# A change to a kernel

A Trainium2 kernel in Tile. Each change is traced through the code before it is run; then its result is given, and at the end why.

## The inputs

From the reference program:

~~~python
D_MODEL = 1024
BATCH = 1
SEQ = 512
DEPTH = 2
N_GROUPS = 4
GROUP_WIDTH = D_MODEL // N_GROUPS
D_MIX = N_GROUPS * GROUP_WIDTH
N_HEADS = 4
HEAD_DIM = GROUP_WIDTH // N_HEADS
CHUNK = 128
RET_CHUNK = 128
Q_BLOCK = 128
MLA_Q_LORA = D_MODEL // 4
MLA_KV_LORA = D_MODEL // 8
MLA_NOPE = HEAD_DIM
MLA_ROPE = HEAD_DIM // 2
MLA_V = HEAD_DIM
ROPE_BASE = 10000.0
D_FF = 4 * D_MODEL
EPS = 1e-6
IN_SPLIT_SIZES = (
    2 * GROUP_WIDTH,
    GROUP_WIDTH, GROUP_WIDTH, GROUP_WIDTH, GROUP_WIDTH,
    GROUP_WIDTH, GROUP_WIDTH, GROUP_WIDTH, N_HEADS,
    MLA_Q_LORA, MLA_KV_LORA, MLA_ROPE,
)
N_IN = sum(IN_SPLIT_SIZES)
IN_SPLIT_POINTS = tuple(np.cumsum(IN_SPLIT_SIZES)[:-1].tolist())
kernel_name = 'hymba_style_four_mixer_hybrid'
_drawn_inputs = setup_inputs
def setup_inputs(seed: int = 0) -> dict:
    key = jax.random.key(seed)
    ks = jax.random.split(key, 18)
    f32 = jnp.float32
    def nrm(k, shape, scale):
        return jax.random.normal(k, shape, f32) * scale
    def gain(k, shape):
        return 1.0 + 0.02 * jax.random.normal(k, shape, f32)
    return {
        'x': nrm(ks[0], (BATCH, SEQ, D_MODEL), 1.0),
        'g_mix_norm': gain(ks[1], (DEPTH, D_MODEL)),
        'w_in': nrm(ks[2], (DEPTH, D_MODEL, N_IN), D_MODEL ** -0.5),
        'b_forget': 2.0 + 0.1 * jax.random.normal(ks[3], (DEPTH, N_HEADS), f32),
        'g_sgu': gain(ks[4], (DEPTH, GROUP_WIDTH)),
        'w_spatial': nrm(ks[5], (DEPTH, N_HEADS, CHUNK, CHUNK), CHUNK ** -0.5),
        'b_spatial': gain(ks[6], (DEPTH, N_HEADS, CHUNK)),
        'g_mla_q': gain(ks[7], (DEPTH, MLA_Q_LORA)),
        'w_uq': nrm(ks[8], (DEPTH, MLA_Q_LORA, N_HEADS * (MLA_NOPE + MLA_ROPE)), MLA_Q_LORA ** -0.5),
        'g_mla_kv': gain(ks[9], (DEPTH, MLA_KV_LORA)),
        'w_ukv': nrm(ks[10], (DEPTH, MLA_KV_LORA, N_HEADS * (MLA_NOPE + MLA_V)), MLA_KV_LORA ** -0.5),
        'g_group_out': gain(ks[11], (DEPTH, D_MIX)),
        'w_out': nrm(ks[12], (DEPTH, D_MIX, D_MODEL), D_MIX ** -0.5),
        'g_ffn_norm': gain(ks[13], (DEPTH, D_MODEL)),
        'w_up': nrm(ks[14], (DEPTH, D_MODEL, D_FF), D_MODEL ** -0.5),
        'w_down': nrm(ks[15], (DEPTH, D_FF, D_MODEL), D_FF ** -0.5),
        'g_final': gain(ks[16], (D_MODEL,)),
    }
def setup_inputs(seed=0):
    import zlib
    import numpy as np
    out = dict(_drawn_inputs(seed))
    spreads = {}
    factors = {'g_sgu': 30.435,
     'b_spatial': 19.811,
     'g_mla_q': 6.762,
     'g_mla_kv': 3.573,
     'g_group_out': 2.971,
     'g_final': 8.085,
     'g_ffn_norm': 2.726}
    for name, (base, spread) in spreads.items():
        noise = np.random.default_rng([zlib.crc32(name.encode()), seed]).standard_normal(out[name].shape)
        drawn = base * np.exp(spread * noise) if base else spread * noise
        out[name] = __import__('jax').numpy.asarray(drawn.astype(out[name].dtype))
    for name, factor in factors.items():
        out[name] = (out[name] * factor).astype(out[name].dtype)
    return out
~~~

## The kernel

This version passes the check below. Parts that the changes do not touch are left out, as marked.

~~~python
from contextlib import ExitStack
import numpy as np
import concourse.bacc as bacc
import concourse.bass as bass
import concourse.tile as tile
from concourse import mybir
from concourse._compat import with_exitstack
from concourse.bass_utils import run_bass_kernel_spmd
F32 = mybir.dt.float32
F32R = mybir.dt.float32r
BF16 = mybir.dt.bfloat16
AF = mybir.ActivationFunctionType
ALU = mybir.AluOpType
AX = mybir.AxisListType
PSUM = bass.MemoryType.PSUM
P = 128
T = 512
NCH = T // P
DM = 1024
KD = DM // P
DEPTH = 2
NH = 4
HD = 64
GW = 256
DFF = 4096
EPS = 1e-6
NG2 = 420
ROPE_BASE = 10000.0
QBLK = 8
NU = 37
NW = 5
NBIG = 10
PV = {}
# ... lines 34 to 37 left out
NPV = _o
CC = {}
# ... lines 40 to 43 left out
NCC = _o
class _Tile:
    def __init__(self, od, pool, tag, bufs, shape, dtype, psum):
        self.pool, self.tag, self.bufs, self.shape, self.dtype, self.psum = pool, tag, bufs, shape, dtype, psum
        self.name = f"{tag}_{len(od.tiles)}"
        self.real = None
        self.left = 0
        self.seq = od.tag_n.setdefault(tag, [0, bufs, []])
        self.writes, self.reads = [], []
        self.held = False
        od.tiles.append(self)
    def view(self):
        n = int(np.prod(self.shape[1:]))
        return _View(self, (), 0, self.shape[0], np.arange(n, dtype=np.int32).reshape(self.shape[1:]), self.dtype)
    def get(self):
        if self.real is None:
            self.real = self.pool.tile(list(self.shape), self.dtype, tag=self.tag, bufs=self.bufs, name=self.name)
        return self.real
class _View:
    def __init__(self, tile, steps, p0, p1, idx, dtype):
        self.tile, self.steps, self.p0, self.p1, self.idx, self.dtype = tile, steps, p0, p1, idx, dtype
    @property
    def shape(self):
        return (self.p1 - self.p0,) + self.idx.shape
    def __getitem__(self, key):
        key = key if isinstance(key, tuple) else (key,)
        p0, p1, _ = key[0].indices(self.p1 - self.p0)
        idx = self.idx[key[1:]] if len(key) > 1 else self.idx
        return _View(self.tile, self.steps + (("i", key),), self.p0 + p0, self.p0 + p1, idx, self.dtype)
    def rearrange(self, pat, **kw):
        rhs = pat.split("->")[1].split()
        lhs = pat.split("->")[0].replace("(", " ( ").replace(")", " ) ").split()
        size, grp, d = dict(kw), None, 0
        for t in lhs[1:]:
            if t == "(":
                grp = []
            elif t == ")":
                n, miss = self.idx.shape[d], None
                for g in grp:
                    if g in size:
# ... lines 84 to 91 left out
            else:
                size[t] = self.idx.shape[d]
                d += 1
        out, grp = [], None
        for t in pat.split("->")[1].replace("(", " ( ").replace(")", " ) ").split()[1:]:
# ... lines 97 to 103 left out
            else:
                out.append(size[t])
        return _View(self.tile, self.steps + (("r", pat, kw),), self.p0, self.p1, self.idx.reshape(out), self.dtype)
    def bitcast(self, dt):
        return _View(self.tile, self.steps + (("c", dt),), self.p0, self.p1, self.idx, dt)
    def to_broadcast(self, shape):
        return _View(self.tile, self.steps + (("b", shape),), self.p0, self.p1, np.broadcast_to(self.idx, shape[1:]), self.dtype)
    def get(self):
        ap = self.tile.get()
        for s in self.steps:
            if s[0] == "i":
                ap = ap[s[1]]
            elif s[0] == "r":
                ap = ap.rearrange(s[1], **s[2])
            elif s[0] == "c":
                ap = ap.bitcast(s[1])
            else:
                ap = ap.to_broadcast(s[1])
        return ap
    def region(self):
        if self.tile.psum:
            return (0, P, 0, 1 << 20)
        return (self.p0, self.p1, int(self.idx.min()), int(self.idx.max()) + 1)
def _meets(a, b):
    return a[0] < b[1] and b[0] < a[1] and a[2] < b[3] and b[2] < a[3]
class _Op:
    __slots__ = ("eng", "call", "cost", "lat", "succ", "npred", "ready", "tiles", "prio", "no", "start", "unit", "alt", "table")
class _Order:
    LAT = {"pe": 200.0, "act": 150.0, "dve": 130.0, "pool": 160.0, "sp": 1900.0}
    def __init__(self, nc):
        self.eng = {"pe": nc.tensor, "act": nc.scalar, "dve": nc.vector, "pool": nc.gpsimd, "sp": nc.sync}
        self.tiles, self.tag_n, self.ops = [], {}, []
        self.prio = 0.0
        self.unit = None
    def proxy(self, name):
        od = self
        class E:
            def __getattr__(self, fn):
                return lambda *a, **k: od.record(name, fn, a, k)
        return E()
    def copy(self, out, src):
        self.either(("dve", "tensor_copy", (out, src), {}), ("act", "copy", (out, src), {}))
    def scale(self, out, src, s):
        self.either(("dve", "tensor_scalar", (out, src, s, None), {"op0": ALU.mult}), ("act", "activation", (out, src, AF.Copy), {"scale": s}))
    def either(self, a, b):
        self.record(*a)
        o = self.ops[-1]
        o.alt = {a[0]: (o.cost, o.call), b[0]: (self.cost(b[0], b[1], b[2][0], [b[2][1]], b[3]), self.caller(*b))}
    def caller(self, eng, fn, args, kw):
        e = self.eng[eng]
        def call():
            g = lambda a: a.get() if isinstance(a, _View) else a
            getattr(e, fn)(*[g(a) for a in args], **{n: g(a) for n, a in kw.items()})
        return call
    def cost(self, eng, fn, out, ins, k):
        n = int(np.prod(out.shape[1:])) if isinstance(out, _View) else 0
        ps = any(v.tile.psum for v in ins)
        if eng == "pe":
            if fn == "transpose":
                return 109.0
            a, b = [v for v in ins if not v.tile.psum][-2:]
            n = int(np.prod(b.shape[1:]))
            if a.dtype == F32:
                return 2.16 * n / 2.4 if a.shape[-1] == HD else max(4 * n / 2.4 + 4, 208.0)
            return max(n / 2.4 + 13.3, 110.0)
        ptr = any(v.shape[1:] == (1,) for v in ins[1:] + [x for x in (k.get("scale"), k.get("bias")) if isinstance(x, _View)])
        if fn == "tensor_tensor_scan":
            return 70.0 + 2.08 * n
        if eng == "dve":
            ni = max([n] + [int(np.prod(v.shape[1:])) for v in ins])
            fast = fn in ("tensor_copy", "tensor_scalar") and not ps and not out.tile.psum
            return 68.0 + (62.0 if ptr and fn != "tensor_tensor" else 0.0) + (0.52 if fast else 1.042) * ni
        if eng == "act":
            return (52.0 if ps else 94.0) + (93.0 if ptr else 0.0) + 0.833 * n + (93.0 if k.get("accum_out") is not None else 0.0)
        if fn == "memset":
            return 100.0 + 0.5 * n
        if k.get("op") == ALU.pow:
            return 300.0 + 165.0 * n
        return 133.0 + 2.13 * n
    def record(self, eng, fn, args, kw):
        outs, ins = [], list(kw.pop("beside", ()))
        for i, a in enumerate(args):
            if isinstance(a, _View):
                (outs if i == 0 else ins).append(a)
        for n, a in kw.items():
            if isinstance(a, _View):
                (outs if n == "accum_out" else ins).append(a)
        o = _Op()
        o.eng = "sp" if fn == "dma_start" else eng
        o.no = len(self.ops)
        o.prio, o.unit = self.prio, self.unit
        if fn == "dma_start":
            v = (outs + ins)[0]
            o.cost = max(400.0, v.shape[0] * np.prod(v.shape[1:]) * 4 / 350.0)
        else:
            o.cost = self.cost(eng, fn, outs[0], ins, kw)
        o.lat = self.LAT[o.eng]
        o.succ, o.npred, o.ready, o.start = [], 0, 0.0, None
        o.call = self.caller(eng, fn, args, kw)
        o.alt = None
        o.table = next((n for a, n in ((AF.Exp, "exp"), (AF.Tanh, "exp"), (AF.Ln, "ln")) if a in args), None) if eng == "act" else None
        deps = {}
        def dep(p):
            lat = p.lat
            if p.eng == o.eng == "pe":
                lat = 0.0
            elif o.eng in ("pool", "pe"):
                lat += 70.0
            deps[p.no] = max(deps.get(p.no, 0.0), lat)
        o.tiles = []
        for v, wr in [(x, False) for x in ins] + [(x, True) for x in outs]:
            t, r = v.tile, v.region()
            for p, q in t.writes:
                if p is not o and _meets(r, q):
                    dep(p)
            if wr:
                for p, q in t.reads:
                    if p is not o and _meets(r, q):
                        dep(p)
            if t not in o.tiles:
                o.tiles.append(t)
                t.left += 1
                if not t.writes:
                    t.no = len(t.seq[2])
                    t.seq[2].append(t)
            if wr:
                inside = lambda q: r[0] <= q[0] and q[1] <= r[1] and r[2] <= q[2] and q[3] <= r[3]
                t.writes = [x for x in t.writes if not inside(x[1])]
                t.reads = [x for x in t.reads if not inside(x[1])]
                t.writes.append((o, r))
            else:
                t.reads.append((o, r))
        for n, lat in deps.items():
            self.ops[n].succ.append((o, lat))
            o.npred += 1
        self.ops.append(o)
    def schedule(self):
        import heapq
        engs = ["pe", "act", "dve", "pool", "sp"]
        free = dict.fromkeys(engs, 0.0)
        cand = {e: [] for e in engs}
        live = dict.fromkeys(self.tag_n, 0)
        started = [-1]
        ev, order, tick = [], [], [0]
        def push(t, e):
            tick[0] += 1
            heapq.heappush(ev, (t, tick[0], e))
        def add(o):
            for e in o.alt or (o.eng,):
                cand[e].append(o)
                push(max(o.ready, free[e]), e)
        for o in self.ops:
            if o.npred == 0:
                add(o)
        waiting, table, first = {}, None, 1e9
        while ev:
            t, _, e = heapq.heappop(ev)
            if isinstance(e, _Tile):
                live[e.tag] -= 1
                for w in waiting.pop(e.tag, ()):
# ... lines 264 to 268 left out
            for o in cand[e]:
                if o.ready > t:
                    continue
                key = o.prio
                if o.unit is not None and e in ("act", "dve"):
                    key = o.no - (URGENT if o.unit <= started[0] + 2 else 0.0)
                if best is not None and key >= best[0]:
                    continue
                ok = True
                for x in o.tiles:
                    if x.held:
                        continue
                    used, bufs, allt = live[x.tag], x.bufs, x.seq
                    if used >= bufs:
                        ok = False
                        waiting.setdefault(x.tag, set()).add(e)
                        break
                    early = x.no - allt[0]
                    if early > AHEAD or early > 0 and bufs - used <= min(RESERVE.get(x.tag, 0), early):
                        ok = False
                        waiting.setdefault(x.tag, set()).add(e)
                        break
# ... lines 291 to 297 left out
            o = best[1]
            for x in o.alt or (e,):
                cand[x].remove(o)
            if o.alt:
                o.eng, (o.cost, o.call), o.lat = e, o.alt[e], self.LAT[e]
            o.start = t
            order.append(o)
            for x in o.tiles:
                if x.held:
                    continue
                live[x.tag] += 1
                x.held = True
                q = x.seq
                while q[0] < len(q[2]) and q[2][q[0]].held:
                    q[0] += 1
                for w in waiting.pop(x.tag, ()):
                    push(t, w)
            if e == "pe":
                first = min(first, t)
            if e == "pe" and o.unit is not None and o.unit > started[0]:
                started[0] = o.unit
                push(t, "act")
                push(t, "dve")
            end = t + o.cost * (2.0 if e == "pe" and t < first + PE_COLD else 1.0)
            if e == "act" and o.table and o.table != table:
                end += TABLE_LOAD if table else 0.0
                table = o.table
            free[e] = end
            push(end, e)
            for x in o.tiles:
                x.left -= 1
                if x.left == 0:
                    push(end + o.lat, x)
            for s, lat in o.succ:
                s.npred -= 1
                s.ready = max(s.ready, end + lat)
                if s.npred == 0:
                    add(s)
        assert len(order) == len(self.ops)
        self.total = max(free.values())
        return order
    def issue(self):
        for o in self.schedule():
            o.call()
URGENT = 1e9
TABLE_LOAD = 1300.0
PE_COLD = 4000.0
RESERVE = {"u": 16, "quad": 3, "big": 12}
AHEAD = 60
@with_exitstack
def hybrid_kernel(ctx: ExitStack, tc: tile.TileContext, xT_d, xt_d, par_d, sgu_d, gf_d, con_d, con2_d, wg2_d, win_d, wmla_d, wout_d, wup_d, wdn_d, out_d):
    nc = tc.nc
    od = _Order(nc)
    V, S, G, PE, Q = (od.proxy(n) for n in ("dve", "act", "pool", "pe", "sp"))
    const = ctx.enter_context(tc.tile_pool(name="const", bufs=1))
    wpool = ctx.enter_context(tc.tile_pool(name="wpool", bufs=1))
    up = ctx.enter_context(tc.tile_pool(name="up", bufs=1))
    sm = ctx.enter_context(tc.tile_pool(name="sm", bufs=1))
    psp = ctx.enter_context(tc.tile_pool(name="psp", bufs=1, space=PSUM))
    ctx.enter_context(tc.manual_schedule())
    def mk(pool, tag, bufs, shape, dt=F32, psum=False):
        return _Tile(od, pool, tag, bufs, shape, dt, psum).view()
    def cst(name, shape, dt=F32):
        return mk(const, name, 1, shape, dt)
    def psum(tag):
        return mk(psp, tag, {"acc": 2, "s": 3, "t": 2, "pv": 1}[tag], (P, T), psum=True)
    def u(dt=F32):
        return mk(up, "u", NU, (P, T), dt)
    def big():
        return mk(wpool, "big", NBIG, (P, 1024))
    def pair(dt=F32):
        t = big()
        t = t if dt == F32 else t.bitcast(dt)
        return t[:, 0:T], t[:, T:2 * T]
    def quad():
        return mk(up, "quad", 3, (P, 13 * P))
    def small(w=16, bufs=24):
        return mk(sm, f"sm{w}", bufs, (P, w))
    class prio:
        def __init__(self, ahead):
            self.ahead = ahead
        def __enter__(self):
            self.old = od.ahead
            od.ahead = self.ahead
        def __exit__(self, *a):
            od.ahead = self.old
    od.ahead = 0.0
    rec = od.record
    def record(*a):
        od.prio = len(od.ops) - od.ahead
        rec(*a)
    od.record = record
    def mm(out, a, b, start, stop, **kw):
        PE.matmul(out, a, b, start=start, stop=stop, **kw)
    def tr(out, a):
        PE.transpose(out, a, ident)
    def three(ps, ah, al, bh, bl, first, last, **kw):
        mm(ps, ah, bh, first, False, **kw)
        mm(ps, ah, bl, False, False, **kw)
        mm(ps, al, bh, False, last, **kw)
    chunk = lambda c: slice(c * P, (c + 1) * P)
    def split(dst_h, dst_l, src):
        S.copy(dst_h, src)
        V.tensor_tensor(dst_l, src, dst_h.bitcast(F32), op=ALU.subtract)
    nunit = [0]
    class Unit:
        def __init__(self, src, n=1024, nsplit=None, first=None, raw=None, by=None):
            k = nsplit or n
            self.no = nunit[0]
# ... lines 407 to 409 left out
            if raw is None:
                self.raw = load(src, n, first, by=by)
            self.h = mk(wpool, "wh", NW, (P, 1024), F32R)
            self.l = mk(wpool, "wl", NW, (P, 1024), F32R)
# ... lines 414 to 417 left out
            od.unit = None
    def load(src, n=1024, first=None, tile=None, by=None):
        raw = big() if tile is None else tile
        for c in ((0, n),) if first is None else ((0, first), (first, n)):
            (by or Q).dma_start(raw[:, c[0]:c[1]], src[:, c[0]:c[1]])
        return raw
    def weights(ref, n, size=1024):
        return [Unit(ref(i), size) for i in range(n)]
    class using:
        def __init__(self, unit):
            self.no = unit.no
        def __enter__(self):
            od.unit = self.no
        def __exit__(self, *a):
            od.unit = None
# ... lines 433 to 449 left out
    def C(n):
        o, w = CC[n]
        return con[:, o:o + w]
    def later(a, b):
        Q.dma_start(con[:, a:b], con_d[:, a:b])
    def PR(n, l):
        o, w = PV[n]
        return par[:, l * NPV + o:l * NPV + o + w]
# ... lines 458 to 468 left out
    for _ in range(WARM):
        mm(warm[:, 0:256], ones, state.rearrange("p a b -> p (a b)"), True, True)
    mwide = cst("mwide", (P, T))
    G.memset(mwide[:, 0:T - P], 0.0)
    def rsqrt(dst, src, scale, eps):
        n = src.shape[-1]
        ms = small()
        V.tensor_scalar(ms[:, :n], src, scale, eps, op0=ALU.mult, op1=ALU.add)
        G.tensor_tensor(dst, ms[:, :n], mhalf[:, :n], op=ALU.pow)
    def split_gain(src, g, to=None):
        h, lo = to or (u(F32R), u(F32R))
        S.activation(h, src, AF.Copy, scale=g)
        V.scalar_tensor_tensor(lo, src, g, h.bitcast(F32), op0=ALU.mult, op1=ALU.subtract)
        return h, lo
    def tok_rsqrt(acc, n, eps):
        ah, al = u(F32R), u(F32R)
        split(ah, al, acc)
        pt = psum("t")
        mm(pt, onesr, ah, True, False)
        mm(pt, onesr, al, False, True)
        ms, r = small(), small()
        for c in range(NCH):
            V.tensor_tensor_reduce(acc[:, chunk(c)], pt[:, chunk(c)], ident, 1.0 / n, eps, op0=ALU.mult, op1=ALU.add, accum_out=ms[:, c:c + 1])
        G.tensor_tensor(r[:, 0:NCH], ms[:, 0:NCH], mhalf[:, 0:NCH], op=ALU.pow)
        return r
    h4 = lambda t: t.rearrange("p (h d) -> p h d", h=NH)
    def bcast_tok(r):
        rh, rl = mk(sm, "smr", 4, (P, 4), F32R), small()
        V.tensor_copy(rh, r[:, 0:NCH])
        V.tensor_tensor(rl[:, 0:NCH], r[:, 0:NCH], rh.bitcast(F32), op=ALU.subtract)
        dh, dl = u(F32R), u(F32R)
        for d, x in ((dh, rh.bitcast(F32)), (dl, rl)):
            V.tensor_tensor(h4(d), ident[:, None, :].to_broadcast([P, NCH, P]), x[:, 0:NCH, None].to_broadcast([P, NCH, P]), op=ALU.mult)
        pb = psum("t")
        mm(pb, onesr, dh, True, False)
        mm(pb, onesr, dl, False, True)
        return pb
    h8 = lambda t: t.rearrange("p (h d) -> p h d", h=8)
    class Norm:
        def __init__(self, g):
            self.g = g
            self.h, self.l = [None] * KD, [None] * KD
            self.acc = None
        def feed(self, k):
            xk = xT(k)
            self.h[k], self.l[k] = split_gain(xk, self.g[:, k:k + 1])
            first = self.acc is None
            if first:
                self.acc = u()
            sq = self.acc if first else u()
            S.activation(sq, xk, AF.Square)
            if not first:
                (G if k < KD - 2 else V).tensor_tensor(self.acc, self.acc, sq, op=ALU.add)
        def finish(self):
            self.r = tok_rsqrt(self.acc, DM, EPS)
            self.rbc = u()
            V.tensor_copy(self.rbc, bcast_tok(self.r))
    x2 = lambda c, hf: xt[:, c, hf * T:(hf + 1) * T]
    class TokNorm:
        def __init__(self, g):
            self.g = g
            self.h, self.l = [None] * KD, [None] * KD
            self.ss = small(16)
        def feed(self, c, hf):
            S.activation(u(), x2(c, hf), AF.Square, scale=DM ** -0.5, accum_out=self.ss[:, 2 * c + hf:2 * c + hf + 1])
        def turn(self, hf):
            for k in range(4 * hf, 4 * hf + 4):
                tp = psum("t")
                for c in range(NCH):
                    tr(tp[:, chunk(c)], xt[:, c, k * P:(k + 1) * P])
                self.h[k], self.l[k] = split_gain(tp, self.g[:, k:k + 1])
        def mean(self):
            ms = small()
            V.scalar_tensor_tensor(ms[:, 0:NCH], self.ss[:, 0:8:2], EPS, self.ss[:, 1:8:2], op0=ALU.add, op1=ALU.add)
            return ms
        def square(self):
            self.r2 = small()
            V.reciprocal(self.r2[:, 0:NCH], self.mean()[:, 0:NCH])
        def finish(self):
            self.r = small()
            G.tensor_tensor(self.r[:, 0:NCH], self.mean()[:, 0:NCH], mhalf[:, 0:NCH], op=ALU.pow)
            self.rbc = u()
            V.tensor_copy(self.rbc, bcast_tok(self.r))
    def tok_group(us, ncols, nrm, evac, banks):
        kper = KD // len(us)
        step = len(banks)
        for c0 in range(0, NCH, step):
# ... lines 556 to 563 left out
            for i in range(step):
                evac(c0 + i, ps[i])
    def feat_tile(w, ks, evac, m, o0=0, bank="acc"):
        ps = psum(bank)
        nk = len(ks)
        for k in range(nk):
            o = o0 + k * P
            with using(w):
                three(ps, w.h[:, o:o + P], w.l[:, o:o + P], ks[k][0], ks[k][1], k == 0, k == nk - 1)
        evac(m, ps)
    def attention(terms, vtile, grp):
        ys = []
        for pr in range(2):
            pv = psum("pv")
            PTs = []
            for hh in range(2):
                h = 2 * pr + hh
                PT = quad()
# ... lines 582 to 609 left out
        V.tensor_tensor(s0, s0, s1, op=ALU.add)
# ... lines 611 to 618 left out
    def tok_to_feat(yt, grp):
        out = []
        for m in range(2):
            tp = psum("t")
            for c in range(NCH):
                tr(tp[:, chunk(c)], yt(c)[:, chunk(m)])
            out.append(split_gain(tp, grp[:, m:m + 1]))
        return out
    def std_heads(src, dst, eps):
        st = small(16)
        V.tensor_reduce(st[:, 0:4], h4(src), AX.X, ALU.add)
        V.tensor_scalar(st[:, 4:8], st[:, 0:4], -1.0 / HD, None, op0=ALU.mult)
        V.tensor_tensor(h4(dst), h4(src), st[:, 4:8, None].to_broadcast([P, NH, HD]), op=ALU.add)
        sq = u()
        S.activation(sq[:, 0:256], dst, AF.Square)
        V.tensor_reduce(st[:, 8:12], h4(sq[:, 0:256]), AX.X, ALU.add)
        rsqrt(st[:, 12:16], st[:, 8:12], 1.0 / HD, eps)
        V.tensor_tensor(h4(dst), h4(dst), st[:, 12:16, None].to_broadcast([P, NH, HD]), op=ALU.mult)
# ... lines 637 to 642 left out
    for l in range(DEPTH):
# ... lines 644 to 652 left out
        def evac_g2(c, ps):
            z = u()
            S.activation(z[:, :NG2], ps[:, :NG2], AF.Copy, scale=mix.r[:, c:c + 1])
            V.tensor_tensor(f[:, c * 4:c * 4 + 4], z[:, 0:4], PR("bf", l), op=ALU.add)
            sq = u()
            S.activation(sq[:, 0:256], z[:, 4:260], AF.Square, accum_out=ssq[:, c:c + 1])
            S.activation(sq[:, 256:384], z[:, 260:388], AF.Square, accum_out=ssq[:, 4 + c:5 + c])
            z2[c] = z
# ... lines 661 to 663 left out
        S.activation(e, ab, AF.Exp, scale=-1.0)
        S.activation(e, e, AF.Ln, bias=1.0)
        S.activation(small(16), e, AF.Exp)
        V.scalar_tensor_tensor(lf, f, 0.0, e, op0=ALU.min, op1=ALU.subtract)
# ... lines 668 to 718 left out
        for pr in range(2):
            ps = psum("s")
            o = pr * P
            three(ps, mkv.h[:, o:o + P], mkv.l[:, o:o + P], cT[2][0], cT[2][1], True, True)
            k0, k1 = u(), u()
            od.copy(k0[0:64], ps[0:64])
# ... lines 725 to 728 left out
        for c2 in range(2):
            v = u()
            ps = psum("s")
            for cc in range(2):
                cs = chunk(2 * c2 + cc)
                three(ps[:, cc * 256:(cc + 1) * 256], cT[2][0][:, cs], cT[2][1][:, cs], mkv.h[:, 256:512], mkv.l[:, 256:512], True, True)
            od.copy(v, ps)
            vD += [v[:, 0:256], v[:, 256:512]]
# ... lines 737 to 777 left out
        def evac_v(c, ps):
            S.activation(vCB[c], ps, AF.Copy, scale=mix.r[:, c:c + 1])
        tok_group(weights(lambda i: win_d[l, 8 + i], 4), 512, mix, evac_v, ["acc"])
        with prio(CAHEAD):
            yC = attention(lambda h: tC[h], lambda c: vCB[c], grp[:, 4:6])
# ... lines 783 to 789 left out
        def evac_b(c, ps):
            dr = small(8, 4)
            V.tensor_scalar(dr, C("dec")[:, c * 8:(c + 1) * 8], mix.r[:, c:c + 1], None, op0=ALU.mult)
            z, a, b = u(), qkB[c], u()
            V.tensor_tensor(h8(z), h8(ps), dr[:, :, None].to_broadcast([P, 8, HD]), op=ALU.mult)
            cs = slice(c * HD, (c + 1) * HD)
            V.tensor_tensor(h8(a), h8(z), C("cosb")[:, None, cs].to_broadcast([P, 8, HD]), op=ALU.mult)
            sb = C("sinb")[:, None, cs].to_broadcast([P, 8, HD])
            V.tensor_tensor(h8(b)[:, :, 0:32], h8(z)[:, :, 32:64], sb[:, :, 0:32], op=ALU.mult)
            V.tensor_tensor(h8(b)[:, :, 32:64], h8(z)[:, :, 0:32], sb[:, :, 32:64], op=ALU.mult)
            V.tensor_tensor(a, a, b, op=ALU.add)
        tok_group(weights(lambda i: win_d[l, 4 + i], 4), 512, mix, evac_b, ["acc"])
        gate = [None] * NCH
        def evac_g(c, ps):
            rh = small(8, 4)
            r = mix.r[:, c:c + 1]
            V.tensor_scalar(rh[:, 0:1], r, 0.5, None, op0=ALU.mult)
            gz, th = u(), u()
            S.activation(gz[:, 0:256], ps[:, 0:256], AF.Copy, scale=r)
            S.activation(th[:, 0:256], ps[:, 0:256], AF.Tanh, scale=rh[:, 0:1])
            V.scalar_tensor_tensor(gz[:, 0:256], th[:, 0:256], 1.0, gz[:, 0:256], op0=ALU.add, op1=ALU.mult)
            gate[c] = gz
        tok_group(weights(lambda i: win_d[l, 12 + i], 2), 256, mix, evac_g, ["acc"])
        yB = []
        for c in range(NCH):
# ... lines 815 to 822 left out
            for p in range(2):
                for hh in range(2):
                    mm(ss[hh][:, p * P:(p + 1) * P], qt[half[hh], 256 + p * P:256 + (p + 1) * P], qt[half[hh], p * P:(p + 1) * P], True, True)
            for hh in range(2):
                V.tensor_tensor(h4(pt)[:, hh:NH:2], ss[hh][:, 0:256].rearrange("p (h t) -> p h t", h=2), tri[:, None, :].to_broadcast([P, 2, P]), op=ALU.mult)
            po = psum("s")
            for p in range(2):
                if c:
                    mm(po[:, p * P:(p + 1) * P], qt[:, p * P:(p + 1) * P], state[:, p], True, False)
                for hh in range(2):
                    h = 2 * p + hh
                    mm(po[:, h * HD:(h + 1) * HD], pt[:, h * P:(h + 1) * P], vb[:, 256 + h * HD:256 + (h + 1) * HD], c == 0, c == 0 or hh == 1)
            if c < NCH - 1:
                kv = psum("t")
                for p in range(2):
                    mm(kv[:, p * P:(p + 1) * P], a[:, 256 + p * P:256 + (p + 1) * P], vb[:, 256 + p * P:256 + (p + 1) * P], True, True)
                kv3 = kv[:, 0:256].rearrange("p (a b) -> p a b", a=2)
                for q in range(2):
# ... lines 841 to 851 left out
            rsqrt(st[:, 1:2], st[:, 0:1], 1.0 / GW, 4.0 * EPS)
            od.scale(yb, yb, st[:, 1:2])
            yB.append(yb)
        yBT = tok_to_feat(lambda c: yB[c], grp[:, 2:4])
        ua = quad()[:, 0:1024].rearrange("p (c d) -> p c d", c=NCH)
        va = quad()[:, 0:1024].rearrange("p (h c d) -> p h c d", h=NH, c=NCH)
        def evac_a(c, ps):
            z, w = u(), u()
            r = mix.r[:, c:c + 1]
            S.activation(z, ps, AF.Copy, scale=r)
            S.activation(w, ps, AF.Square, scale=r)
            V.tensor_scalar(w, w, 0.044715, 1.0, op0=ALU.mult, op1=ALU.add)
            V.tensor_tensor(w, w, z, op=ALU.mult)
            S.activation(w, w, AF.Tanh, scale=(2.0 / np.pi) ** 0.5)
            V.scalar_tensor_tensor(z[:, 256:512], w[:, 256:512], 1.0, z[:, 256:512], op0=ALU.add, op1=ALU.mult)
            V.scalar_tensor_tensor(ua[:, c], w[:, 0:256], 1.0, z[:, 0:256], op0=ALU.add, op1=ALU.mult)
            std_heads(z[:, 256:512], w[:, 0:256], 4.0 * EPS)
            V.tensor_tensor(va[:, :, c], h4(w[:, 0:256]), h4(sgu[:, l * GW:(l + 1) * GW]), op=ALU.mult)
        tok_group(weights(lambda i: win_d[l, 14 + i], 4), 512, mix, evac_a, ["acc"])
        ya = quad()[:, 0:1024].rearrange("p (c d) -> p c d", c=NCH)
        for p in range(2):
            pm = psum("s")
            for hh in range(2):
                h = 2 * p + hh
                mm(pm[:, hh * 256:(hh + 1) * 256], wsT[:, chunk(h)], va[:, h].rearrange("p c d -> p (c d)"), True, True)
            for hh in range(2):
                h = 2 * p + hh
# ... lines 879 to 886 left out
        for c in range(NCH):
            od.scale(ya[:, c], ya[:, c], st[:, 4 + c:5 + c])
        yAT = tok_to_feat(lambda c: ya[:, c], grp[:, 0:2])
        nrm = TokNorm(PR("ffn", l))
        nout = [0]
        def out_group(units, ks, last=False):
            for hf in range(2):
                us = [Unit(wout_d[l, un]) for un in units[hf]]
                for c in range(NCH):
                    ps = psum(rot[nout[0] % 5])
                    nout[0] += 1
                    for k in range(len(ks)):
                        w, o = us[k // 2], k % 2 * T
                        with using(w):
                            three(ps, ks[k][0][:, chunk(c)], ks[k][1][:, chunk(c)], w.h[:, o:o + T], w.l[:, o:o + T], k == 0, k == len(ks) - 1)
                    V.tensor_tensor(x2(c, hf), ps, x2(c, hf), op=ALU.add)
                    if last:
                        nrm.feed(c, hf)
                if last:
                    nrm.turn(hf)
        out_group([[0, 1], [2, 3]], yD + yC)
        out_group([[4], [5]], yBT)
        out_group([[6], [7]], yAT, True)
        nrm.square()
        fin = l + 1 == DEPTH
        nxt = TokNorm(None if fin else PR("mix", l + 1))
        kin = list(zip(nrm.h, nrm.l))
        nq = DFF // P // QBLK
        if fin:
            gf = load(gf_d)
        quarters = [{} for _ in range(nq)]
        def ups(qf):
            X = quarters[qf]
            def part(t):
                kk, g, jj = t // 4, t // 2 % 2, t % 2
                def evac(m, ps):
                    a = u()
                    od.either(("act", "activation", (a, ps, AF.Relu), {}), ("dve", "tensor_scalar", (a, ps, 0.0, None), {"op0": ALU.max}))
                    for hf in range(2):
                        key = f"{hf + 1}{kk + 1}", g
                        if not jj:
                            X[key] = u()
                        dst, a2 = X[key][:, jj * 256:jj * 256 + 256], a[:, hf * 256:hf * 256 + 256]
                        od.either(("act", "activation", (dst, a2, AF.Square), {}), ("dve", "tensor_tensor", (dst, a2, a2), {"op": ALU.mult}))
                feat_tile(Unit(wup_d[l, qf * QBLK + t]), kin, evac, t, bank=rot2[t % 4])
            return [lambda t=t: part(t) for t in range(QBLK)]
        def downs(qf):
            X = quarters[qf]
            W = lambda g, b: wdn_d[l, qf, g, b]
            R, B, E = {}, [None] * 2, [None] * 2
            def product(x, raws, bank, first, done):
                xs = []
                for g in range(2):
                    h, lo = u(F32R), u(F32R)
                    split(h, lo, X[x, g])
                    xs.append((h, lo))
                ws = [Unit(None, raw=raws[g]) for g in range(2)]
                for p in range(2):
                    ps = bank(p)
                    for g in range(2):
                        for jj in range(2):
                            o = jj * 256 + p * P
                            w, cs = ws[g], slice(jj * T, (jj + 1) * T)
                            with using(w):
                                three(ps, xs[g][0][:, o:o + P], xs[g][1][:, o:o + P], w.h[:, cs], w.l[:, cs],
                                      first and g == 0 and jj == 0, g == 1 and jj == 1, skip_group_check=True)
                    done(p, ps)
            def bank(banks, tag):
                def get(p):
                    banks[p] = banks[p] or psum(tag)
                    return banks[p]
                return get
            def add(c, hf, ps, done=False):
                V.scalar_tensor_tensor(x2(c, hf), ps, nrm.r2[:, c:c + 1], x2(c, hf), op0=ALU.mult, op1=ALU.add)
                if done and qf == nq - 1:
                    nxt.feed(c, hf)
                    if hf + 1 == 2 and fin:
                        finish(c)
            def finish(c):
                ms, r = small(), small()
                gained = [x2(c, 0), u()]
                for hf in range(2):
                    V.tensor_tensor(gained[hf], x2(c, hf), gf[:, hf * T:(hf + 1) * T], op=ALU.mult)
                V.tensor_scalar(ms[:, 0:1], nxt.ss[:, 2 * c:2 * c + 1], nxt.ss[:, 2 * c + 1:2 * c + 2], EPS, op0=ALU.add, op1=ALU.add)
                G.tensor_tensor(r[:, 0:1], ms[:, 0:1], mhalf[:, 0:1], op=ALU.pow)
                V.tensor_scalar(gained[1], gained[1], r[:, 0:1], None, op0=ALU.mult)
                Q.dma_start(out_d[:, c, T:2 * T], gained[1])
                S.activation(gained[0], gained[0], AF.Copy, scale=r[:, 0:1])
                S.dma_start(out_d[:, c, 0:T], gained[0])
            def fetch(*blocks):
                for b in blocks:
                    R[b] = [load(W(g, b), tile=quad()[:, 0:1024] if b == 1 else None) for g in range(2)]
            def diff(dst, a, b, op=ALU.subtract):
                for g in range(2):
                    V.tensor_tensor(dst(g), a(g), b(g), op=op)
            Xv = lambda k: lambda g: X[k, g]
            Rv = lambda k: lambda g: R[k][g]
            def p1():
                fetch(0)
                product("11", R[0], bank(B, "acc"), True, lambda p, ps: add(p, 0, ps))
            def p2():
                fetch(2)
                product("12", R[2], lambda p: psum("t"), True, lambda p, ps: add(p, 0, ps, True))
            def p6():
                fetch(1, 3)
                for g in range(2):
                    X["S3", g] = u()
                diff(Xv("S3"), Xv("11"), Xv("21"))
                diff(Rv(1), Rv(1), Rv(0))
                diff(Rv(3), Rv(3), Rv(1))
                diff(Xv("21"), Xv("21"), Xv("22"), ALU.add)
                diff(Xv("11"), Xv("21"), Xv("11"))
                product("11", R[3], bank(B, None), False, lambda p, ps: add(p + 2, 0, ps))
            def p7():
                diff(Rv(0), Rv(3), Rv(0))
                product("S3", R[0], bank(E, "s"), True, lambda p, ps: add(p + 2, 1, ps))
            def p4():
                fetch(2)
                diff(Rv(2), Rv(2), Rv(3))
                product("22", R[2], bank(E, None), False, lambda p, ps: add(p + 2, 0, ps, True))
                if qf == nq - 1 and not fin:
                    nxt.turn(0)
            def p5():
                product("21", R[1], bank(B, None), False, lambda p, ps: add(p + 2, 1, ps, True))
            def p3():
                fetch(3)
                diff(Xv("12"), Xv("12"), Xv("11"))
                product("12", R[3], bank(B, None), False, lambda p, ps: add(p, 1, ps, True))
                if qf == nq - 1 and not fin:
                    nxt.turn(1)
            return [p1, p2, p6, p7, p4, p5, p3]
        for part in ups(0):
            part()
        for qf in range(nq):
            a, b = downs(qf), ups(qf + 1) if qf + 1 < nq else []
            for i in range(max(len(a), len(b))):
                for part in b[i:i + 1] + a[i:i + 1]:
                    part()
        mix = nxt
    od.issue()
CAHEAD = 0.0
WARM = 5
def _constants():
    f = np.float32
    con = np.zeros((P, NCC), f)
    def put(n, a):
        o, w = CC[n]
        con[:, o:o + w] = a.reshape(P, w)
    i = np.arange(P)
    put("ident", np.eye(P, dtype=f))
    put("tri", (i[:, None] <= i[None, :]).astype(f))
    pos = np.arange(T, dtype=f)
    def ang(half):
        inv = np.power(ROPE_BASE, -np.arange(half) / half).astype(f)
        a = (pos[:, None] * inv[None, :]).astype(np.float64)
        return np.cos(a), np.sin(a)
    cb, sb = ang(HD // 2)
    tok = lambda a: a.reshape(NCH, P, -1).transpose(1, 0, 2)
    put("cosb", tok(np.concatenate([cb, cb], 1)))
    put("sinb", tok(np.concatenate([-sb, sb], 1)))
    lg = np.log1p(-np.exp2(-5.0 - np.arange(NH)))
    e = (np.arange(T)[:, None] + 1.0) * lg[None, :]
    put("dec", tok(np.concatenate([np.exp(e), np.exp(-e) * HD ** -0.5], 1)))
    ck, sk = ang(16)
    put("cosk", tok(np.concatenate([ck, ck], 1)))
    put("sink", tok(np.concatenate([-sk, sk], 1)))
    sc = 96.0 ** -0.5
    rope = np.concatenate([ck, ck, -sk, sk], 1).T * sc
    nope = np.full((64, T), sc)
    put("tab0", np.concatenate([nope, rope], 0))
    put("tab1", np.concatenate([rope, nope], 0))
    con2 = np.where(i[None, :] <= i[:, None], 0.0, -1e30).astype(f)
    return con, con2
def _layout(inp):
    g = {k: np.asarray(v) for k, v in inp.items()}
    f = np.float32
# ... lines 1063 to 1072 left out
    def units(w, kper):
        K, n = w.shape
        return w.reshape(K // (P * kper), kper, P, n).transpose(0, 2, 1, 3).reshape(-1, P, kper * n)
    wi, wg2, win, wmla, wout, wup, wdn = g["w_in"], [], [], [], [], [], []
    for l in range(DEPTH):
# ... lines 1078 to 1094 left out
        rows = g["w_out"][l].reshape(4, 2, P, 2, T)
        wout.append(np.stack([rows[gi, :, :, hf].transpose(1, 0, 2).reshape(P, 1024) for gi, hf in
                              ((3, 0), (2, 0), (3, 1), (2, 1), (1, 0), (1, 1), (0, 0), (0, 1))]))
        wup.append(g["w_up"][l].reshape(KD, P, DFF // P, P).transpose(2, 1, 0, 3).reshape(DFF // P, P, 1024))
# ... lines 1099 to 1106 left out
def kernel(**inputs):
    arrays = _layout(inputs)
    nc = bacc.Bacc("TRN2", target_bir_lowering=False, num_devices=1)
    args = [nc.dram_tensor(n, a.shape, mybir.dt.from_np(a.dtype), kind="ExternalInput").ap() for n, a in arrays.items()]
    args.append(nc.dram_tensor("out", (P, NCH, DM), F32, kind="ExternalOutput").ap())
    with tile.TileContext(nc) as tc:
        hybrid_kernel(tc, *args)
    r = run_bass_kernel_spmd(nc, [arrays], core_ids=[0])
    o = r.results[0]["out"]
    return np.ascontiguousarray(o.transpose(1, 0, 2).reshape(T, DM))[None]
~~~

## The check

Each version is built for the chip and then run in the instruction-level simulator with its race detector on. The run must end, and the outputs must be finite and agree with the reference within bounds. A version can fail by a data race, a semaphore race, a deadlock, NaN or inf, wrong values, a read of memory that it has not written, or a refusal by the build. The simulator fills memory that was never written with NaN and refuses most reads of bytes that still belong to an earlier tile. Tile gives a tile its slot at its first write; tiles of one tag take their slots in the order in which the code first writes them, while other ready work may be reordered; a deadlock over slots is found when the kernel is built.

## Change 1, to the kernel above

~~~diff
--- before.py
+++ after.py
@@ -189,15 +189,16 @@
             if isinstance(a, _View):
                 (outs if n == "accum_out" else ins).append(a)
         o = _Op()
-        o.eng = "sp" if fn == "dma_start" else eng
+        adds = fn == "dma_start" and "accum_op" in kw
+        o.eng = "pool" if adds else "sp" if fn == "dma_start" else eng
         o.no = len(self.ops)
         o.prio, o.unit = self.prio, self.unit
         if fn == "dma_start":
             v = (outs + ins)[0]
-            o.cost = max(400.0, v.shape[0] * np.prod(v.shape[1:]) * 4 / 350.0)
+            o.cost = 1000.0 if adds else max(400.0, v.shape[0] * np.prod(v.shape[1:]) * 4 / 350.0)
         else:
             o.cost = self.cost(eng, fn, outs[0], ins, kw)
-        o.lat = self.LAT[o.eng]
+        o.lat = ADD_LAT if adds else self.LAT[o.eng]
         o.succ, o.npred, o.ready, o.start = [], 0, 0.0, None
         o.call = self.caller(eng, fn, args, kw)
         o.alt = None
@@ -340,6 +341,7 @@
         for o in self.schedule():
             o.call()
 URGENT = 1e9
+ADD_LAT = 10000.0
 TABLE_LOAD = 1300.0
 PE_COLD = 4000.0
 RESERVE = {"u": 16, "quad": 3, "big": 12}
@@ -973,48 +975,55 @@
                 Q.dma_start(out_d[:, c, T:2 * T], gained[1])
                 S.activation(gained[0], gained[0], AF.Copy, scale=r[:, 0:1])
                 S.dma_start(out_d[:, c, 0:T], gained[0])
-            def fetch(*blocks):
-                for b in blocks:
-                    R[b] = [load(W(g, b), tile=quad()[:, 0:1024] if b == 1 else None) for g in range(2)]
+            def fetch(name, b, tile=None):
+                R[name] = [load(W(g, b), tile=tile and tile()) for g in range(2)]
             def diff(dst, a, b, op=ALU.subtract):
                 for g in range(2):
-                    V.tensor_tensor(dst(g), a(g), b(g), op=op)
-            Xv = lambda k: lambda g: X[k, g]
-            Rv = lambda k: lambda g: R[k][g]
+                    V.tensor_tensor(X[dst, g], X[a, g], X[b, g], op=op)
+            def plus(name, src):
+                for g in range(2):
+                    G.dma_start(R[name][g], W(g, src) if isinstance(src, int) else R[src][g], accum_op=ALU.add)
+            def negate(name):
+                for g in range(2):
+                    S.activation(R[name][g], R[name][g], AF.Copy, scale=-1.0)
             def p1():
-                fetch(0)
-                product("11", R[0], bank(B, "acc"), True, lambda p, ps: add(p, 0, ps))
+                fetch("A", 0)
+                product("11", R["A"], bank(B, "acc"), True, lambda p, ps: add(p, 0, ps))
+                fetch("B", 3)
+                negate("B")
+                fetch("C", 1, lambda: quad()[:, 0:1024])
+                plus("C", "B")
+                negate("A")
+                plus("A", 1)
             def p2():
-                fetch(2)
-                product("12", R[2], lambda p: psum("t"), True, lambda p, ps: add(p, 0, ps, True))
-            def p6():
-                fetch(1, 3)
+                fetch("D", 2)
+                product("12", R["D"], lambda p: psum("t"), True, lambda p, ps: add(p, 0, ps, True))
+                plus("B", "A")
+            def p7():
                 for g in range(2):
                     X["S3", g] = u()
-                diff(Xv("S3"), Xv("11"), Xv("21"))
-                diff(Rv(1), Rv(1), Rv(0))
-                diff(Rv(3), Rv(3), Rv(1))
-                diff(Xv("21"), Xv("21"), Xv("22"), ALU.add)
-                diff(Xv("11"), Xv("21"), Xv("11"))
-                product("11", R[3], bank(B, None), False, lambda p, ps: add(p + 2, 0, ps))
-            def p7():
-                diff(Rv(0), Rv(3), Rv(0))
-                product("S3", R[0], bank(E, "s"), True, lambda p, ps: add(p + 2, 1, ps))
+                diff("S3", "21", "11")
+                diff("21", "21", "22", ALU.add)
+                diff("N2", "11", "21")
+                product("S3", R["C"], bank(E, "s"), True, lambda p, ps: add(p + 2, 1, ps))
+            def p6():
+                product("N2", R["B"], bank(B, None), False, lambda p, ps: add(p + 2, 0, ps))
+                plus("B", 2)
+            def p5():
+                product("21", R["A"], bank(B, None), False, lambda p, ps: add(p + 2, 1, ps, True))
             def p4():
-                fetch(2)
-                diff(Rv(2), Rv(2), Rv(3))
-                product("22", R[2], bank(E, None), False, lambda p, ps: add(p + 2, 0, ps, True))
+                product("22", R["B"], bank(E, None), False, lambda p, ps: add(p + 2, 0, ps, True))
                 if qf == nq - 1 and not fin:
                     nxt.turn(0)
-            def p5():
-                product("21", R[1], bank(B, None), False, lambda p, ps: add(p + 2, 1, ps, True))
             def p3():
-                fetch(3)
-                diff(Xv("12"), Xv("12"), Xv("11"))
-                product("12", R[3], bank(B, None), False, lambda p, ps: add(p, 1, ps, True))
+                fetch("F", 3)
+                diff("12", "12", "N2", ALU.add)
+                product("12", R["F"], bank(B, None), False, lambda p, ps: add(p, 1, ps, True))
                 if qf == nq - 1 and not fin:
                     nxt.turn(1)
-            return [p1, p2, p6, p7, p4, p5, p3]
+            for g in range(2):
+                X["N2", g] = X["11", g]
+            return [p1, p2, p7, p6, p5, p4, p3]
         for part in ups(0):
             part()
         for qf in range(nq):
~~~

### Trace

1. The hunks in order:
 - `record`: a `dma_start` with `accum_op` becomes a "pool" op with cost 1000 and latency `ADD_LAT`.
 - `ADD_LAT = 10000.0` is a new module constant.
 - `fetch`, `diff` and the new `plus` and `negate`: weight blocks get names "A", "B", "C", "D", "F". "C" lies in two `quad` tiles, the others in `big` tiles.
 - `p1`..`p7` are rewritten. Weight sums move from VectorE to accumulating DMAs. Banks `B` ("acc"), `E` ("s") and "t" stay.
 - The returned order changes from `[p1, p2, p6, p7, p4, p5, p3]` to `[p1, p2, p7, p6, p5, p4, p3]`.
 - `X["N2", g] = X["11", g]` is an alias made when `downs(qf)` is called.

2. Recording of an adding DMA. `G.dma_start(R[name][g], W(g, src) ..., accum_op=ALU.add)` has its destination as argument 0, so it is an out. An SBUF source is a `_View` and becomes an in; a DRAM source is not tracked. Is the read of the destination missed? The loop over `ins` and `outs` calls `dep(p)` for every meeting write in both cases, and for meeting reads when writing. So a read-modify-write is ordered after the load, after `negate` and after earlier splits. `ADD_LAT` affects modelled time, and through it the order in which `issue` calls the ops, but adds or removes no dependency.

3. Legality of the adding DMA. Source and destination are float32, (128, 1024), in DRAM or SBUF. The Trainium skill's DMA page says accumulation during DMA needs GpSimd's software descriptors, and `G` is `nc.gpsimd`. It also warns that nothing holds the destination bytes between the read and the write, so an earlier DMA's semaphore must be waited for. The chain `plus("A", 1)` then `plus("B", "A")` has a read-after-write, and `plus("B", "A")` then `plus("B", 2)` has a write-after-write. Both are in the tile accesses that Tile turns into semaphores; the code adds no untracked alias.

4. Weight values, with W0..W3 the four blocks.
 - `p1`: A = W0 and is used; B = W3, negated to -W3; C = W1, plus B gives W1 - W3; A is negated and W1 added, giving W1 - W0.
 - `p2`: D = W2; B += A gives W1 - W0 - W3.
 - After `p6`, `plus("B", 2)` gives W1 - W0 - W3 + W2.
 - Is `plus("C", "B")` exposed to the later change of B? `plus("B", "A")` writes B, which has that DMA in `t.reads`, so it follows it.

5. Products against the old ones.
 - `p7`: (X21 - X11)(W1 - W3), equal to the old (X11 - X21)(W3 - W1).
 - `diff("21", "21", "22", ALU.add)` then leaves X21 + X22, and N2 = X11 - X21 - X22, the negative of the old value in "11".
 - `p6`: N2 times the negated weight sum; the two signs cancel.
 - `p5`: (X21 + X22)(W1 - W0), as before.
 - `p4`: X22(W2 - W0 + W1 - W3), as before.
 - `p3`: X12 + N2, the old X12 - X11, times W3.
 The algebra holds.

6. PSUM groups. `B` starts in `p1` with `first` True and takes `p6`, `p5`, `p3` with False; the old order was `p6`, `p5`, `p3` too. `E` starts in `p7` and is continued in `p4`. `p4` now comes after `p5`, but `p5` uses only `B`, so `E` holds P7 until `p4`. Closed by `bank(E, None)` finding `banks[p]` set.

7. The alias "N2". For qf = 0, `ups(0)` runs in full before `downs(0)`. For later qf, the previous loop has run `max(7, 8)` = 8 trips, so all eight `ups` parts have filled the quarter. "11" therefore exists at the alias.

8. Slots. In `big`, A and B take four tiles from `p1`, D takes two in `p2`, and one `up` weight may be beside them: about seven against 10. F comes after A and B have been last read. C takes two of three `quad` tiles. In `u`, written order peaks near 35: 16 for `kin`, 8 for X, up to 4 for the next quarter, 2 for S3, 4 for a product and a passing `a`. The old order has the same peak; 37 slots hold it.

9. The new order against `add`. Which columns are final when a `done` call is made? The `done` calls in new order are `p2` for (0,0) and (1,0); `p5` for (2,1) and (3,1); `p4` for (2,0) and (3,0); `p3` for (0,1) and (1,1). `nxt.turn(0)` after `p4` has c = 0..3 of half 0 complete, and `nxt.turn(1)` after `p3` has half 1 complete. For layer 0 this closes.

10. For the last layer, `add` contains:
 `nxt.feed(c, hf)`
 `if hf + 1 == 2 and fin: finish(c)`
 At qf = 3, l = 1, `p5` calls `add(2, 1, ps, True)`. `nxt.feed(2, 1)` writes `ss[:, 5:6]`. Then `finish(2)` is recorded and reads `nxt.ss[:, 2 * c:2 * c + 1]`, which is `ss[:, 4:5]`. Who writes column 4? Only `feed(2, 0)`, called from `add(2, 0, ps, True)` in `p4`, and `p4` now follows `p5`. In the old order `p4` came first, so `finish` had both halves.

11. Could scheduling mend this? `record` makes a read depend only on writes already in `t.writes`. When `finish(2)` is recorded, no write meets column 4. The later `feed(2, 0)` meets that read in `t.reads` and is made to follow it. The read thus precedes the write on every schedule. `ss` is `small(16)`, a fresh `sm16` tile for this `TokNorm`, with no memset; columns 0 and 2 come from `p2`, columns 5 and 7 from `p5`, columns 4 and 6 from nobody yet. With 24 shared slots and many earlier `small()` tiles, the column is unwritten in this tile and may hold an earlier tile's bytes.

12. The same happens for c = 3 with column 6. In addition `finish(2)` takes `gained = [x2(c, 0), ...]` and multiplies `x2(2, 0)` by the gain before `p4` adds its last product, so the rows stored would be wrong even with a defined sum. For c = 0 and 1, `p2` precedes `p3` and column 2c is written.

13. Weighing. The DMA accumulation and the signs hold as far as the printed code shows. The certain fault is `finish(2)` in the last quarter of the last layer: `V.tensor_scalar(ms[:, 0:1], nxt.ss[:, 4:5], ...)` reads a column that this tile has not written. The wrong values in `x2(2, 0)` would show only after it. The forecast is a failure by reading memory not written.

Verdict before the run: it reads memory that it has not written, or goes out of bounds (chance of passing: 3 in 100).

### Result

The version read memory that it had not written, or went out of bounds.

~~~text
RuntimeError: Attempt to read data for sbuf tensor sm16_1684_9834 (id: 1700) accessed memory that's potentially conflicting with
  - sm16_1166_5426 (line 60, id: 963)
~~~

## Trying a fix

Steps 10 and 11 found this fault. `sm16_1684_9834` is likely `nxt.ss`, read at an unwritten column whose bytes still belong to `sm16_1166_5426`, created at line 60. `finish(c)` must follow whichever half comes last: half 0 for c = 2, 3; half 1 for c = 0, 1.

~~~diff
--- before.py
+++ after.py
@@ -963,5 +963,5 @@
                 if done and qf == nq - 1:
                     nxt.feed(c, hf)
-                    if hf + 1 == 2 and fin:
+                    if hf == (1 if c < 2 else 0) and fin:
                         finish(c)
             def finish(c):
~~~

In the last quarter `p4` now calls `finish(2)` and `finish(3)`, after `p5` fed half 1; `p3` still finishes 0 and 1. Both columns and both halves of `xt` are then final, and each c is finished once. The order `p5`, `p4`, which gives `plus("B", 2)` room, stays. No tile is added. The remaining risk is a fault of the accumulating DMAs that the early stop hid, such as a race or wrong values. Chance of passing: 83 in 100.

The patched version passed the check.

The run confirms that the patched line closes the fault in the simulator; it was not run on a chip. It cures the fault: `finish(2)` and `finish(3)` are now called in `p4`, each after its own `feed` of half 0, and `finish(0)` and `finish(1)` are still called in `p3`. It adds no more order than the sums need and keeps the whole change. The condition is tied to the returned list, so a change to the order of `p4` and `p5`, or of `p2` and `p3`, would have to revisit it.

## Why change 1 failed

The rule comes from the code: every column that `finish(c)` reads has to be written in this tile by a `feed` recorded before it, because `record` orders a read only after writes already recorded. The old list `[p1, p2, p6, p7, p4, p5, p3]` protected the line, since p4 fed half 0 of rows 2 and 3 before p5 fed half 1. A chip would meet the fault too: the code takes the power of a sum holding stale bytes.

The trace in hindsight. Steps 10 and 11 decided it, and both hold. Step 12's second fault, the early gain on `x2(2, 0)`, is real by the code and absent from the patched version, since `finish(2)` now follows p4's addition to `x2(2, 0)`.

Step 8's "about seven" omits `gf = load(gf_d)`, one more `big` tile in the last layer; eight still fits in 10.

The passing run supports, in the simulator only, the conclusions of steps 2 to 9 on the adding DMAs, the signs, the banks and the slots. What a chip does with the adding DMAs is not shown.

To carry over. When a change reorders steps that share a completion callback, check whether the callback's trigger, such as "half 1 is done", still means that every part it reads has been recorded.
